# A change to a kernel

A Trainium2 kernel in raw Bass. Each change is traced through the code before it is run; then its result is given, and at the end why.

## The inputs

From the reference program:

~~~python
D_MODEL = 1024
BATCH = 1
SEQ = 512
DEPTH = 2
GRID_W = 64
CTX_LEN = 256
N_MIXERS = 2
N_ATTN_LAYERS = (DEPTH + N_MIXERS - 1) // N_MIXERS
N_GLA_LAYERS = DEPTH // N_MIXERS
RMS_EPS = 1e-6
ATTN_HEAD_DIM = 64
ATTN_HEADS = D_MODEL // ATTN_HEAD_DIM
ATTN_KV_HEADS = 4
ATTN_GROUP = ATTN_HEADS // ATTN_KV_HEADS
WINDOW = 128
ATTN_BLOCK = 128
ATTN_HALO = -(-WINDOW // ATTN_BLOCK) * ATTN_BLOCK
ROPE_THETA = 10000.0
ROPE_AXIS_DIM = ATTN_HEAD_DIM // 2
GLA_HEADS = 4
GLA_KEY_DIM = D_MODEL // 2 // GLA_HEADS
GLA_VAL_DIM = D_MODEL // GLA_HEADS
GLA_GATE_RANK = 16
GLA_GATE_NORM = 16.0
GLA_CHUNK = 64
N_EXPERTS = 16
N_GROUPS = 4
EXPERTS_PER_GROUP = N_EXPERTS // N_GROUPS
TOP_K = 2
D_EXPERT = D_MODEL // 2
MOE_BLOCK = 256
kernel_name = 'hybrid_swa_gla_grouped_moe_dit'
F32 = jnp.float32
_drawn_inputs = setup_inputs
def setup_inputs(seed: int = 0) -> dict:
    key = jax.random.key(seed)
    ks = jax.random.split(key, 23)
    def nrm(k, shape, scale):
        return jax.random.normal(k, shape, F32) * scale
    D = D_MODEL
    qkv_w = ATTN_HEADS * ATTN_HEAD_DIM + 2 * ATTN_KV_HEADS * ATTN_HEAD_DIM
    kd = GLA_HEADS * GLA_KEY_DIM
    vd = GLA_HEADS * GLA_VAL_DIM
    return {
        'x': nrm(ks[0], (BATCH, SEQ, D), 1.0),
        'c': nrm(ks[1], (BATCH, D), 1.0),
        'ctx': nrm(ks[2], (BATCH, CTX_LEN, D), 1.0),
        'c_ctx': nrm(ks[3], (D,), 1.0),
        'ada_w': nrm(ks[4], (DEPTH, D, 6 * D), 0.5 * D ** -0.5),
        'ada_b': nrm(ks[5], (DEPTH, 6 * D), 0.02),
        'norm_mix_g': 1.0 + nrm(ks[6], (DEPTH, D), 0.05),
        'norm_ffn_g': 1.0 + nrm(ks[7], (DEPTH, D), 0.05),
        'final_g': 1.0 + nrm(ks[8], (D,), 0.05),
        'attn_w_qkv': nrm(ks[9], (N_ATTN_LAYERS, D, qkv_w), D ** -0.5),
        'attn_w_o': nrm(ks[10], (N_ATTN_LAYERS, ATTN_HEADS * ATTN_HEAD_DIM, D), (ATTN_HEADS * ATTN_HEAD_DIM) ** -0.5),
        'attn_sinks': nrm(ks[11], (N_ATTN_LAYERS, ATTN_HEADS), 0.5),
        'gla_w_in': nrm(ks[12], (N_GLA_LAYERS, D, 2 * kd + 2 * vd), D ** -0.5),
        'gla_w_a1': nrm(ks[13], (N_GLA_LAYERS, 2, D, GLA_GATE_RANK), D ** -0.5),
        'gla_w_a2': nrm(ks[14], (N_GLA_LAYERS, 2, GLA_GATE_RANK, kd), GLA_GATE_RANK ** -0.5),
        'gla_b_a': nrm(ks[15], (N_GLA_LAYERS, 2, kd), 0.1),
        'gla_norm_g': 1.0 + nrm(ks[16], (N_GLA_LAYERS, GLA_VAL_DIM), 0.05),
        'gla_w_o': nrm(ks[17], (N_GLA_LAYERS, vd, D), vd ** -0.5),
        'router_w': nrm(ks[18], (D, N_EXPERTS), D ** -0.5),
        'router_b': nrm(ks[19], (N_EXPERTS,), 0.01),
        'moe_w_gate': nrm(ks[20], (DEPTH, N_EXPERTS, D, D_EXPERT), D ** -0.5),
        'moe_w_up': nrm(ks[21], (DEPTH, N_EXPERTS, D, D_EXPERT), D ** -0.5),
        'moe_w_down': nrm(ks[22], (DEPTH, N_EXPERTS, D_EXPERT, D), D_EXPERT ** -0.5),
    }
def setup_inputs(seed=0):
    import zlib
    import numpy as np
    out = dict(_drawn_inputs(seed))
    spreads = {}
    factors = {'attn_sinks': 8.0, 'gla_b_a': 3.99, 'gla_norm_g': 3.096}
    for name, (base, spread) in spreads.items():
        noise = np.random.default_rng([zlib.crc32(name.encode()), seed]).standard_normal(out[name].shape)
        drawn = base * np.exp(spread * noise) if base else spread * noise
        out[name] = __import__('jax').numpy.asarray(drawn.astype(out[name].dtype))
    for name, factor in factors.items():
        out[name] = (out[name] * factor).astype(out[name].dtype)
    return out
~~~

## The kernel

This version passes the check below. Parts that the changes do not touch are left out, as marked.

~~~python
from contextlib import ExitStack
import numpy as np
import concourse.bass as bass
from concourse import mybir
from concourse.alu_op_type import AluOpType as ALU
ACT = mybir.ActivationFunctionType
F32 = mybir.dt.float32
I32 = mybir.dt.int32
U32 = mybir.dt.uint32
AX = mybir.AxisListType.X
P = 128
D = 1024
KC = D // P
SEQ, CTX = 512, 256
NL, NX = SEQ // P, CTX // P
NT = NL + NX
GRID_W = 64
EPS = 1e-6
NEG = -1e30
PW = 512
RING = 3
HEADS, HD = 16, 64
HQ = 4
GH, GK, GV = 4, 128, 256
RANK = 16
SUB = 32
NE, NG, EPG = 16, 4, 4
# ... lines 28 to 59 left out
        self.arena, self.at, self.end = arena, at, end
# ... lines 61 to 72 left out
        self.eng, self.sem, self.n, self.base = eng, sem, 0, None
# ... lines 74 to 77 left out
def build(nc, a, out):
    with ExitStack() as ctx:
        sem = lambda name: ctx.enter_context(nc.semaphore(name))
        const_np, coff = constants()
        ncon = const_np.shape[1]
        ARENA = 53100
        arena = ctx.enter_context(nc.sbuf_tensor("arena", [P, ARENA], F32))
        slot_idx = ctx.enter_context(nc.sbuf_tensor("slot_idx", [P, NT * 2], U32))
        table_i = ctx.enter_context(nc.sbuf_tensor("table_i", [P, 32], I32))
        ps = [ctx.enter_context(nc.psum_tensor(f"bank{b}", [P, 512], F32)) for b in range(8)]
        mods = nc.dram_tensor("mods", [2, 2 * 6 * D], F32, kind="Internal").ap()
# ... lines 89 to 92 left out
        X = fixed.take(NT, D)
        rows0 = fixed.at
        rows = fixed.take(6, D)
        hT0 = fixed.at
        hT = fixed.take(KC, NT * P)
# ... lines 98 to 101 left out
        stat = fixed.take(256)
        R0 = fixed.at
        C = lambda k: con[:, coff[k][0]:coff[k][1]]
        ident, ones = C("ident"), C("ones")
        region = lambda at=R0, end=ARENA: Region(arena, at, end)
        ss, ms, rstd = stat[:, 0:32], stat[:, 32:64], stat[:, 64:96]
        r = region()
        hbuf = r.take(2, D)
        junk = r.take(D)
# ... lines 111 to 115 left out
        prob, probT = r.take(2, 640), r.take(2, 640)
# ... lines 117 to 120 left out
        o_tok = region(hT0, R0).take(NT, D)
        oT = qT
        wo_tmp = r.take(512)
        r = region()
        H = r.take(NT, D)
        xg = r.take(D)
        xT = r.take(KC, P)
        sil, hid, hidT, ysb = r.take(DE), r.take(DE), r.take(FC, P), r.take(D)
        comb = r.take(4, D)
        rw = r.take(KC, NE)
        rt = Region(arena, r.at, r.at + 96 * 10 + 200)
        sc, sel, posn, s1, s2, M, t96, t96b, slot = [rt.take(NT, NE) for _ in range(9)]
        gs, gpos, g1, gt = [rt.take(NT, NG) for _ in range(4)]
        c1, c2, slotf = rt.take(NT), rt.take(NT), rt.take(NT, 2)
        r.at = rt.at
# ... lines 136 to 142 stand in the diff
        zq = region(hb_at).take(2, 512)
        a2b = region(hb_at + 1024).take(2, 512)
        ktok, kTg, qTg, Vg, G = r.take(NT, 512), r.take(GH, SEQ), r.take(GH, SEQ), r.take(NT, D), r.take(NL, D)
        xc_at = RING * KC * PW + NL * D
# ... lines 147 to 153 left out
        r3 = region(hb_at, hb_at + 2048)
        qh1, qp = r3.take(SEQ), r3.take(SEQ)
        khat = r3.take(NT, P)
        S_tmp = r3.take(GV)
# ... lines 158 to 165 stand in the diff
        rsg = stat[:, 120:128]
        def ring_panel(slot):
            return ring[:, slot].rearrange("p (k n) -> p k n", k=KC)
        def panel(j):
            return ring_panel(j % RING)
# ... lines 171 to 184 left out
        J_WO0 = ADA + 3
        J_M0 = J_WO0 + 2
        J_GLA = J_M0 + 3
        J_WO1 = J_GLA + 6
        J_M1 = J_WO1 + 2
        consts_loaded, c_loaded, c_silu = sem("consts_loaded"), sem("c_loaded"), sem("c_silu")
        x_in, zeroed, zero_ready = sem("x_in"), sem("zeroed"), sem("zero_ready")
# ... lines 192 to 198 stand in the diff
        qkv_product, z_ready, qkv_turned, qkvT_copied = sem("qkv_product"), sem("z_ready"), sem("qkv_turned"), sem("qkvT_copied")
        scores_done, shift_ready, probs_ready = sem("scores_done"), sem("shift_ready"), sem("probs_ready")
        pa_turned, pb_turned, pa_copied, pb_copied = sem("pa_turned"), sem("pb_turned"), sem("pa_copied"), sem("pb_copied")
        pv_done, sinkarg_ready, sinkexp_ready, o_ready = sem("pv_done"), sem("sinkarg_ready"), sem("sinkexp_ready"), sem("o_ready")
        wo_product, wo_added = [sem("wo_product0"), sem("wo_product1")], [sem("wo_added0"), sem("wo_added1")]
        logits_done, gates_exp, picks_ready, ranks_done = sem("logits_done"), sem("gates_exp"), sem("picks_ready"), sem("ranks_done")
        table_ready, scattered = sem("table_ready"), sem("scattered")
# ... lines 206 to 208 left out
        gathered = [sem("gathered_a"), sem("gathered_b")]
        combined = sem("combined")
        a_product, a_copied, z_product, ln_ready, la_ready = sem("a_product"), sem("a_copied"), sem("z_product"), sem("ln_ready"), sem("la_ready")
        gla_product, gla_evac, gla_turned, glaT_copied, silu_g = sem("gla_product"), sem("gla_evac"), sem("gla_turned"), sem("glaT_copied"), sem("silu_g")
        b_done, b_copied, tails_done, tails_exp = sem("b_done"), sem("b_copied"), sem("tails_done"), sem("tails_exp")
        args_ready, exps_ready, kq_ready, khat_ready = sem("args_ready"), sem("exps_ready"), sem("kq_ready"), sem("khat_ready")
        s_done, s_masked, p_done, state_ready, og_done = sem("s_done"), sem("s_masked"), sem("p_done"), sem("state_ready"), sem("og_done")
        og_sq, og_rstd, og_ready = sem("og_sq"), sem("og_rstd"), sem("og_ready")
        out_stored, ones_row = sem("out_stored"), sem("ones_row")
        SMALL = {"sinks": 16, "router": (48, 144), "gla": 96, "grow1": 112}
        NORM = {"mix0": (list(range(NT)), 0), "ffn0": (list(range(NT)), 6), "mix1": (list(range(NT)), 12),
                "ffn1": (list(range(NL)), 18), "final": (list(range(NL)), 22)}
        TURN = {"mix0": 0, "wo0": 6, "ffn0": 12, "mix1": 18, "wo1": 24, "ffn1": 28}
        MODULE = {"mix0": (0, 0, "norm_mix_g"), "ffn0": (0, 3, "norm_ffn_g"), "mix1": (1, 0, "norm_mix_g"), "ffn1": (1, 3, "norm_ffn_g")}
        ROWSEQ = ["mix0", "ffn0", "mix1", "ffn1", "final"]
        gla_steps = ([(0, t) for t in range(NL)] + [(1, t) for t in range(NT)] + [(n, t) for n in (2, 3) for t in range(NT)]
                     + [(n, t) for n in (4, 5) for t in range(NL)])
        gla_last = [max(m for m, (n, _) in enumerate(gla_steps) if n == k) + 1 for k in range(6)]
        turn_of = {m: i for i, m in enumerate([m for m, (n, t) in enumerate(gla_steps) if n < 2 and t < NL])}
        phases = {}
        def barrier(eng):
            phases[eng.engine] = phases.get(eng.engine, 0) + 1
            eng.drain().then_inc(phase_end, 1)
            eng.wait_ge(phase_end, 4 * phases[eng.engine])
        def wait_panel(eng, j, extra=None):
# ... lines 234 to 237 left out
        def _(sp):
# ... lines 239 to 261 left out
            def experts(l, j0, first_waits, extra):
                s = L[l]
                wg = a["moe_w_gate"][l].rearrange("e (k p) n -> e p k n", p=P)
                wu = a["moe_w_up"][l].rearrange("e (k p) n -> e p k n", p=P)
                wd = a["moe_w_down"][l].rearrange("e (f p) n -> e p f n", p=P)
                for n, w in enumerate((wg, wu, wd)):
                    first_waits[n]()
                    load(j0 + n, w[0], FC if n == 2 else KC)
                sp.wait_ge(table_ready, l + 1)
                nblk = sp.value_load(table_i[0:1, 31:32], min_val=NE, max_val=NE + MAX_EXTRA)
                sp.wait_ge(scattered, 16 * 2 * (NT if l == 0 else NT + NL))
                sp.dma_start(xg, xbuf[0:P, :]).then_inc(s["x_loaded"], 16)
                with sp.Fori(1, nblk) as i:
                    e = sp.value_load(table_i[0:1, bass.ds(i, 1)], min_val=0, max_val=NE - 1)
                    sp.wait_ge(s["x_turned"], i)
                    sp.dma_start(xg, xbuf[bass.ds(i * P, P), :]).then_inc(s["x_loaded"], 16)
                    for n, (w, used) in enumerate(((wg, "gate_done"), (wu, "up_done"), (wd, "down_done"))):
                        sp.wait_ge(s[used], i)
                        src = w[bass.ds(e, 1)].rearrange("o p k n -> (o p) k n")
                        load(j0 + n, src, FC if n == 2 else KC)
                sp.wait_ge(s["x_turned"], nblk)
                sp.dma_start(xg, xbuf[bass.ds(nblk * P, P), :]).then_inc(s["x_loaded"], 16)
                return nblk
            n0 = experts(0, J_M0, [lambda: sp.wait_ge(qkv_product, 3 * NT), lambda: sp.wait_ge(wo_product[0], NT),
                                   lambda: sp.wait_ge(wo_product[0], 2 * NT)], None)
            for n in range(6):
                if n < 3:
                    sp.wait_ge(L[0][("gate_done", "up_done", "down_done")[n]], n0)
                else:
                    sp.wait_ge(gla_product, gla_last[n - 3])
                load(J_GLA + n, cols(a["gla_w_in"][0], n))
            for n in range(2):
                sp.wait_ge(gla_product, gla_last[3 + n])
                load(J_WO1 + n, cols(a["gla_w_o"][0], n))
            experts(1, J_M1, [lambda: sp.wait_ge(gla_product, gla_last[5]), lambda: sp.wait_ge(wo_product[1], NL),
                              lambda: sp.wait_ge(wo_product[1], 2 * NL)], n0)
            for t in range(NL):
                sp.wait_ge(normed, NORM["final"][1] + t + 1)
                sp.dma_start(out[t * P:(t + 1) * P, :], H[:, t]).then_inc(out_stored, 16)
            sp.wait_ge(out_stored, 16 * NL)
        @block.gpsimd
        def _(pool):
# ... lines 304 to 311 left out
            def store_mods(js):
                for j in js:
                    pool.wait_ge(mods_added, j + 1)
                    pool.dma_start(mods[:, j * PW:(j + 1) * PW], ada_out[0:2, j % 2]).then_inc(mods_stored[j % 2], 16)
# ... lines 316 to 318 left out
                    pool.wait_ge(mods_stored[k], 16 * (js[-1] + 1) // 2)
# ... lines 320 to 356 stand in the diff
                step(nc.gpsimd.tensor_tensor(stat[:, 130:131], C("one"), C("one"), ALU.mult))
                for t in range(T):
                    m = t + (0 if l == 0 else NT)
                    if t >= 2:
                        pool.wait_ge(combined, m - 1)
                    for c in range(2):
                        pool.indirect_dma_start(
# ... lines 364 to 386 stand in the diff
            small(gnrow, a["gla_norm_g"].to_broadcast([P, GV]))
# ... lines 388 to 391 left out
            for n in range(GH * NL):
                pool.wait_ge(og_sq, n + 1)
                step(nc.gpsimd.tensor_scalar(msg[:, n % 8:n % 8 + 1], ssg[:, n % 8:n % 8 + 1], 1.0 / GV, EPS, ALU.mult, ALU.add))
# ... lines 395 to 439 stand in the diff
                        nc.tensor.matmul(ps[5][:, t * NE:(t + 1) * NE], ones, M[:, t2], start=(t2 == 0), stop=False)
                    nc.tensor.matmul(ps[5][:, t * NE:(t + 1) * NE], C("before"), M[:, t], start=(t == 0), stop=True)
                mm = product(ps[6][:, 0:NE], lambda t: ones, lambda t: M[:, t], T)
                mm.then_inc(ranks_done, 1)
# ... lines 444 to 484 left out
            def ada_fold(j):
# ... lines 486 to 488 left out
                nc.tensor.matmul(ps[6 + j % 2][0:2, :], C("fold"), ada_sum, start=True, stop=True).then_inc(mods_product, 1)
            for j in range(ADA0 + 1):
                if j < ADA0:
                    ada_terms(j)
# ... lines 493 to 499 stand in the diff
                pe.wait_ge(z_ready, m + 1)
                if m >= 2:
                    pe.wait_ge(qkvT_copied, m - 1)
                for c in range(4 if n < 2 else 2):
                    mm = nc.tensor.transpose(ps[2 + m % 2][:, c * P:(c + 1) * P], zb[:, m % 2, c * P:(c + 1) * P], ident)
# ... lines 505 to 568 left out
            for u in range(U + 2):
# ... lines 570 to 572 left out
                    turn_probs(u - 1)
# ... lines 574 to 587 stand in the diff
                product(ps[2 * d][0:RANK, :], lambda k: wa1[:, k, d * RANK:(d + 1) * RANK], lambda k: hT[:, k, 0:SEQ])
                product(ps[2 * d + 1][0:RANK, 0:CTX], lambda k: wa1[:, k, d * RANK:(d + 1) * RANK],
                        lambda k: hT[:, k, SEQ:SEQ + CTX]).then_inc(a_product, 1)
# ... lines 591 to 619 left out
            for u in range(2 * GH):
# ... lines 621 to 651 left out
                if d == 1:
                    pe.wait_ge(s_masked, u + 1)
                    pe.wait_ge(state_ready, 5 * (u + 1))
                    for t in range(NL):
# ... lines 656 to 660 left out
                        for dd in range(2):
                            nc.tensor.matmul(o, qh[dd][:, t * P:(t + 1) * P], S[dd][:, t, :], start=(dd == 0), stop=False)
# ... lines 663 to 673 stand in the diff
            step = Steps(act, act_steps)
# ... lines 675 to 705 stand in the diff
                    return nc.scalar.copy(xT[:, 0:4, :], ps[0][:].rearrange("p (k n) -> p k n", k=4))
                act.wait_ge(s["x_turned"], 1)
                copy_xT().then_inc(s["xT_act"], 1)
                with act.Fori(0, nblk) as i:
                    act.wait_ge(s["gate_done"], i + 1)
                    nc.scalar.activation(sil, ps[2][:], ACT.Silu).then_inc(s["sil_ready"], 1)
                    act.wait_ge(s["x_turned"], i + 2)
                    copy_xT().then_inc(s["xT_act"], 1)
                    act.wait_ge(s["hid_turned"], i + 1)
                    nc.scalar.copy(hidT.rearrange("p f n -> p (f n)"), ps[4][:]).then_inc(s["hidT_ready"], 1)
                    act.wait_ge(s["down_done"], i + 1)
                    nc.scalar.copy(ysb[:, 0:512], ps[5][:]).then_inc(s["y0_ready"], 1)
                    act.wait_ge(s["y0_ready"], i + 1)
                    act.wait_ge(s["y1_ready"], i + 1)
# ... lines 720 to 725 stand in the diff
                    act.wait_ge(mods_product, j)
                nc.scalar.copy(ada_sum, ps[4 + j % 2][:]).then_inc(ada_copied, 1)
            for j in range(ADA0):
# ... lines 729 to 736 stand in the diff
                copy_ada(ADA0 + m)
                act.wait_ge(qkv_turned, m + 1)
                if n < 2:
                    ins = nc.scalar.copy(qT[:, 4 * n:4 * n + 4, t * P:(t + 1) * P], ps[2 + m % 2][:].rearrange("p (k n) -> p k n", k=4))
# ... lines 741 to 750 left out
            for u in range(U + 1):
# ... lines 752 to 769 left out
                if u >= 1:
# ... lines 771 to 776 left out
                    nc.scalar.copy(probT[:, v % 2, 0:na], ps[4][:, 0:na]).then_inc(pa_copied, 1)
                    if v % HQ == HQ - 1:
                        hh = v // HQ
                        sv = att[:, hh % 2]
# ... lines 781 to 791 stand in the diff
                act.wait_ge(a_product, d + 1)
                nc.scalar.copy(aT[0:RANK, d, 0:SEQ], ps[2 * d][0:RANK, :]).then_inc(a_copied, 1)
                nc.scalar.copy(aT[0:RANK, d, SEQ:SEQ + CTX], ps[2 * d + 1][0:RANK, 0:CTX]).then_inc(a_copied, 1)
# ... lines 795 to 813 left out
            for u in range(2 * GH):
# ... lines 815 to 838 left out
                if d == 1:
                    for t in range(NL):
# ... lines 841 to 843 left out
                            act.wait_ge(og_ready, k - 7)
# ... lines 845 to 854 stand in the diff
            dve.wait_ge(c_silu, 1)
            dve.wait_ge(consts_loaded, 16)
            step(nc.vector.tensor_scalar(csil, csil, 1.0, None, ALU.add))
# ... lines 858 to 862 left out
            def add_bias(j):
# ... lines 864 to 867 left out
                nc.vector.tensor_tensor(ada_out[0:2, j % 2], ps[6 + j % 2][0:2, :], ada_bias[0:2, j % 2], ALU.add).then_inc(mods_added, 1)
            for j in range(ADA0):
# ... lines 870 to 909 stand in the diff
                    step(nc.vector.tensor_tensor(pos[:, :, dl:4], pos[:, :, dl:4], g[:, :, 0:4 - dl], ALU.add))
                    step(nc.vector.tensor_tensor(pos[:, :, 0:4 - dl], pos[:, :, 0:4 - dl], g[:, :, 0:4 - dl], ALU.subtract))
            def route(l):
                T = NT if l == 0 else NL
# ... lines 914 to 972 left out
                for c, s in enumerate((s1, s2)):
                    step(tt(fl(t96), fl(slot), fl(s), ALU.mult))
                    step(nc.vector.tensor_reduce(slotf[:, 0:T, c], t96[:, 0:T], AX, ALU.add))
                nc.vector.tensor_copy(slot_idx[:, 0:2 * T], slotf[:, 0:T].rearrange("p a b -> p (a b)")).then_inc(table_ready, 1)
            def gt_(T):
                return gt[:, 0:2].rearrange("p a b -> p (a b)")[:, 0:T]
# ... lines 979 to 986 stand in the diff
                def copy_xT():
                    return nc.vector.tensor_copy(xT[:, 4:8, :], ps[1][:].rearrange("p (k n) -> p k n", k=4))
                dve.wait_ge(s["x_turned"], 1)
                copy_xT().then_inc(s["xT_dve"], 1)
                with dve.Fori(0, nblk) as i:
                    dve.wait_ge(s["sil_ready"], i + 1)
                    dve.wait_ge(s["up_done"], i + 1)
                    nc.vector.tensor_tensor(hid, sil, ps[3][:], ALU.mult).then_inc(s["hid_ready"], 1)
                    dve.wait_ge(s["x_turned"], i + 2)
# ... lines 996 to 1016 stand in the diff
# ... lines 1017 to 1019 left out
                dve.wait_ge(qkv_product, m + 1)
# ... lines 1021 to 1046 left out
            for u in range(U + 2):
# ... lines 1048 to 1078 left out
                if u >= 2 and (u - 2) % HQ == HQ - 1:
# ... lines 1080 to 1090 left out
                    half = HD * (gq % 2)
                    nc.vector.tensor_tensor(o_tok[:, tv, gq * 256:(gq + 1) * 256].rearrange("p (h d) -> p h d", h=HQ),
# ... lines 1093 to 1103 stand in the diff
                t, d = divmod(n, 2)
# ... lines 1105 to 1128 left out
            for u in range(2 * GH):
# ... lines 1130 to 1175 left out
                if d == 1:
                    for t in range(NL):
                        k = h * NL + t
                        dve.wait_ge(og_rstd, k + 1)
                        g = G[:, t, h * GV:(h + 1) * GV]
                        nc.vector.scalar_tensor_tensor(out=g, in0=ps[6 + k % 2][:, 0:GV], scalar=rsg[:, k % 8:k % 8 + 1], in1=g,
                                                       op0=ALU.mult, op1=ALU.mult).then_inc(og_ready, 1)
# ... lines 1183 to 1192 stand in the diff
    import concourse.bacc as bacc
# ... lines 1194 to 1206 left out
~~~

## The check

Each version is built for the chip and then run in the instruction-level simulator with its race detector on. The run must end, and the outputs must be finite and agree with the reference within bounds. A version can fail by a data race, a semaphore race, a deadlock, NaN or inf, wrong values, a read of memory that it has not written, or a refusal by the build. The simulator fills memory that was never written with NaN and refuses most reads of bytes that still belong to an earlier tile.

## Change 1, to the kernel above

~~~diff
--- before.py
+++ after.py
@@ -136,7 +136,6 @@
         cnt, ext, incl, t16, ovb, tab = [r.take(NE) for _ in range(5)] + [r.take(32)]
         big = r.take(MAX_EXTRA, NE)
         rbrow = r.take(NE)
-        junk2 = comb[:, 0]
         r = region()
         hb_at = r.at
         r.take(2, D)
@@ -158,8 +157,11 @@
         r4 = Region(arena, xc_at, xc_at + 2048)
         S = [r4.take(NL, GV) for _ in range(2)]
         qh, scT = [qh0, qh1], [scT0, scT1]
-        r5 = region(hT0, R0)
+        r5 = region(R0 + 9216, R0 + 15360)
         oTg, grow1, wo_tmp1 = r5.take(KC, SEQ), r5.take(D), r5.take(512)
+        gain = arena[:, R0:R0 + D]
+        junks = {"mix0": junk, "mix1": junk, "ffn0": probT.rearrange("p a b -> p (a b)")[:, 0:D],
+                 "ffn1": arena[:, R0 + 5120:R0 + 5120 + D], "final": xg}
         dec = stat[:, 96:104]
         ssg = stat[:, 104:112]
         msg = stat[:, 112:120]
@@ -192,7 +194,7 @@
         panel_loaded = [sem(f"panel_loaded{s}") for s in range(RING)]
         ada_partial, ada_copied, mods_product, mods_added = sem("ada_partial"), sem("ada_copied"), sem("mods_product"), sem("mods_added")
         mods_stored, bias_loaded = [sem("mods_stored0"), sem("mods_stored1")], [sem("bias_loaded0"), sem("bias_loaded1")]
-        rows_loaded, rows_ready, small_loaded = sem("rows_loaded"), sem("rows_ready"), sem("small_loaded")
+        rows_loaded, gates_loaded, small_loaded = sem("rows_loaded"), sem("gates_loaded"), sem("small_loaded")
         phase_end = sem("phase_end")
         sumsq_ready, rstd_ready, normed, h_turned, hT_copied = sem("sumsq_ready"), sem("rstd_ready"), sem("normed"), sem("h_turned"), sem("hT_copied")
         act_steps, dve_steps, pool_steps = sem("act_steps"), sem("dve_steps"), sem("pool_steps")
@@ -320,37 +322,47 @@
             load_bias(0)
             load_bias(1)
             store_mods(range(ADA0))
-            def row_loads(name, gates):
-                l, part, gain = MODULE[name]
+            def row_loads(name):
+                l, part, gain_in = MODULE[name]
                 for stream in range(2):
                     for n, q in enumerate((part + 1, part)):
                         src = mods[stream:stream + 1, (l * 6 + q) * D:(l * 6 + q + 1) * D]
                         pool.dma_start(rows[:, 2 * stream + n], src.to_broadcast([P, D])).then_inc(rows_loaded, 16)
-                gr = a[gain][l:l + 1, :].to_broadcast([P, D])
-                pool.dma_start(arena[:, hT0:hT0 + D], gr).then_inc(rows_loaded, 16)
-                if gates:
-                    for stream in range(2):
-                        src = mods[stream:stream + 1, (l * 6 + part + 2) * D:(l * 6 + part + 3) * D]
-                        pool.dma_start(rows[:, 4 + stream], src.to_broadcast([P, D])).then_inc(rows_loaded, 16)
-            def rstds(name):
-                tiles, q0 = NORM[name]
-                for q in range(q0, q0 + len(tiles)):
-                    pool.wait_ge(sumsq_ready, q + 1)
-                    step(nc.gpsimd.tensor_scalar(ms[:, q:q + 1], ss[:, q:q + 1], 1.0 / D, EPS, ALU.mult, ALU.add))
-                    nc.gpsimd.tensor_tensor(rstd[:, q:q + 1], ms[:, q:q + 1], C("neghalf"), ALU.pow).then_inc(rstd_ready, 1)
+                pool.dma_start(gain, a[gain_in][l:l + 1, :].to_broadcast([P, D])).then_inc(rows_loaded, 16)
+            def gate_loads(name):
+                l, part, _ = MODULE[name]
+                for stream in range(2):
+                    src = mods[stream:stream + 1, (l * 6 + part + 2) * D:(l * 6 + part + 3) * D]
+                    pool.dma_start(rows[:, 4 + stream], src.to_broadcast([P, D])).then_inc(gates_loaded, 16)
+            def rstd_tile(name, t):
+                q = NORM[name][1] + t
+                pool.wait_ge(sumsq_ready, q + 1)
+                step(nc.gpsimd.tensor_scalar(ms[:, q:q + 1], ss[:, q:q + 1], 1.0 / D, EPS, ALU.mult, ALU.add))
+                nc.gpsimd.tensor_tensor(rstd[:, q:q + 1], ms[:, q:q + 1], C("neghalf"), ALU.pow).then_inc(rstd_ready, 1)
             def small(dst, src):
                 pool.dma_start(dst, src).then_inc(small_loaded, 16)
             def experts(l):
                 T = NT if l == 0 else NL
+                pool.wait_ge(h_turned, TURN[f"wo{l}"] + T)
                 small(rw, a["router_w"].rearrange("(k p) e -> p k e", p=P))
                 small(rbrow, a["router_b"].unsqueeze(0).to_broadcast([P, NE]))
-                rstds(f"ffn{l}")
+                for t in range(T):
+                    rstd_tile(f"ffn{l}", t)
+                pool.wait_ge(wo_added[l], 2 * T)
+                gate_loads(f"ffn{l}")
                 pool.wait_ge(table_ready, l + 1)
                 for t in range(T):
                     for c in range(2):
                         pool.indirect_dma_start(
                             out=xbuf[:, :], out_offset=bass.IndirectOffsetOnAxis(ap=slot_idx[:, 2 * t + c:2 * t + c + 1], axis=0),
                             in_=H[:, t], in_offset=None).then_inc(scattered, 16)
+                barrier(pool)
+                nxt = "mix1" if l == 0 else "final"
+                pool.wait_ge(scattered, 16 * 2 * (NT if l == 0 else NT + NL))
+                if l == 0:
+                    row_loads("mix1")
+                else:
+                    pool.dma_start(rows[:, 0], a["final_g"].unsqueeze(0).to_broadcast([P, D])).then_inc(rows_loaded, 16)
                 barrier(pool)
                 nblk = pool.value_load(table_i[0:1, 31:32], min_val=NE, max_val=NE + MAX_EXTRA)
                 pool.wait_ge(L[l]["y_stored"], nblk * 16)
@@ -364,23 +376,25 @@
                             out=comb[:, 2 * (t % 2) + c], out_offset=None, in_=ybuf[:, :],
                             in_offset=bass.IndirectOffsetOnAxis(ap=slot_idx[:, 2 * t + c:2 * t + c + 1], axis=0)
                         ).then_inc(gathered[t % 2], 16)
-                barrier(pool)
+                    if t >= 2:
+                        rstd_tile(nxt, t - 2)
+                rstd_tile(nxt, T - 2)
+                rstd_tile(nxt, T - 1)
             barrier(pool)
-            row_loads("mix0", True)
+            row_loads("mix0")
+            gate_loads("mix0")
             step(nc.gpsimd.memset(kT, 0.0))
-            rstds("mix0")
+            for t in range(NT):
+                rstd_tile("mix0", t)
             barrier(pool)
             store_mods(range(ADA0, ADA))
             nc.gpsimd.memset(rows[:, 0], 0.0).then_inc(zero_ready, 1)
             small(sinkrow[:, 0:HEADS], a["attn_sinks"].to_broadcast([P, HEADS]))
             barrier(pool)
             barrier(pool)
-            barrier(pool)
             pool.wait_ge(zeroed, 16 * 2)
-            row_loads("ffn0", True)
+            row_loads("ffn0")
             experts(0)
-            row_loads("mix1", False)
-            rstds("mix1")
             barrier(pool)
             small(wa1, a["wa1"])
             small(a2b[0:RANK + 1], a["a2b"])
@@ -395,45 +409,50 @@
                 nc.gpsimd.tensor_tensor(rsg[:, n % 8:n % 8 + 1], msg[:, n % 8:n % 8 + 1], C("neghalf"), ALU.pow).then_inc(og_rstd, 1)
             barrier(pool)
             small(grow1, mods[0:1, (6 + 2) * D:(6 + 3) * D].to_broadcast([P, D]))
-            barrier(pool)
-            row_loads("ffn1", True)
+            row_loads("ffn1")
             experts(1)
-            pool.dma_start(rows[:, 0], a["final_g"].unsqueeze(0).to_broadcast([P, D])).then_inc(rows_loaded, 16)
-            rstds("final")
         @block.tensor
         def _(pe):
-            def turn_tiles(name, src, ready_sem, ready0, T):
-                for t in range(T):
-                    g = TURN[name] + t
-                    if ready_sem is not None:
-                        pe.wait_ge(ready_sem, ready0 + t + 1)
-                    if t >= 2:
-                        pe.wait_ge(hT_copied, g - 1)
-                    for k in range(KC):
-                        mm = nc.tensor.transpose(ps[2 * (t % 2) + k // 4][:, (k % 4) * P:(k % 4 + 1) * P],
-                                                 src(t)[:, k * P:(k + 1) * P], ident)
-                    mm.then_inc(h_turned, 1)
+            def turn_tile(name, src, t, ready=None):
+                g = TURN[name] + t
+                if ready is not None:
+                    pe.wait_ge(ready, NORM[name][1] + t + 1)
+                if g >= 2:
+                    pe.wait_ge(hT_copied, g - 1)
+                for k in range(KC):
+                    mm = nc.tensor.transpose(ps[2 * (g % 2) + k // 4][:, (k % 4) * P:(k % 4 + 1) * P],
+                                             src[:, k * P:(k + 1) * P], ident)
+                mm.then_inc(h_turned, 1)
             def product(bank, lhsT, rhs, n=KC):
                 for k in range(n):
                     mm = nc.tensor.matmul(bank, lhsT(k), rhs(k), start=(k == 0), stop=(k == n - 1))
                 return mm
-            def out_project(l, oTx, T, j0, extra):
+            def out_project(l, src, oTx, T, j0, extra):
+                for t in range(T):
+                    turn_tile(f"wo{l}", src[:, t], t)
                 for n in range(2):
                     wait_panel(pe, j0 + n, extra)
-                    for t in range(T):
-                        m = n * T + t
-                        if m >= 4:
-                            pe.wait_ge(wo_added[l], m - 3)
-                        product(ps[4 + m % 4][:], lambda k: oTx[:, k, t * P:(t + 1) * P],
-                                lambda k: panel(j0 + n)[:, k, :]).then_inc(wo_product[l], 1)
+                for t in range(T + 2):
+                    if t < T:
+                        pe.wait_ge(hT_copied, TURN[f"wo{l}"] + t + 1)
+                        for n in range(2):
+                            m = 2 * t + n
+                            if m >= 3:
+                                pe.wait_ge(wo_added[l], m - 2)
+                            product(ps[4 + m % 3][:], lambda k: oTx[:, k, t * P:(t + 1) * P],
+                                    lambda k: panel(j0 + n)[:, k, :]).then_inc(wo_product[l], 1)
+                    if 1 <= t <= T:
+                        turn_tile(f"ffn{l}", H[:, t - 1], t - 1, normed)
+                    if t >= 2:
+                        v = t - 2
+                        if v == 0:
+                            pe.wait_ge(small_loaded, SMALL["router"][l])
+                        pe.wait_ge(hT_copied, TURN[f"ffn{l}"] + v + 1)
+                        mm = product(ps[7][:, v * NE:(v + 1) * NE], lambda k: hT[:, k, v * P:(v + 1) * P], lambda k: rw[:, k, :])
+                mm.then_inc(logits_done, 1)
             def experts(l, j0, extra):
                 T = NT if l == 0 else NL
                 s = L[l]
-                pe.wait_ge(small_loaded, SMALL["router"][l])
-                pe.wait_ge(hT_copied, TURN[f"ffn{l}"] + T)
-                for t in range(T):
-                    mm = product(ps[4][:, t * NE:(t + 1) * NE], lambda k: hT[:, k, t * P:(t + 1) * P], lambda k: rw[:, k, :])
-                mm.then_inc(logits_done, 1)
                 pe.wait_ge(picks_ready, l + 1)
                 for t in range(T):
                     for t2 in range(t):
@@ -493,7 +512,8 @@
                 if j >= 1:
                     ada_fold(j - 1)
             barrier(pe)
-            turn_tiles("mix0", lambda t: hbuf[:, t % 2], normed, NORM["mix0"][1], NT)
+            for t in range(NT):
+                turn_tile("mix0", hbuf[:, t % 2], t, normed)
             barrier(pe)
             def turn_z(m):
                 n = m // NT
@@ -574,14 +594,11 @@
                 if u >= 2:
                     values(u - 2)
             barrier(pe)
-            turn_tiles("wo0", lambda t: o_tok[:, t], None, 0, NT)
-            pe.wait_ge(hT_copied, TURN["wo0"] + NT)
-            out_project(0, oT, NT, J_WO0, None)
-            barrier(pe)
-            turn_tiles("ffn0", lambda t: H[:, t], normed, NORM["ffn0"][1], NT)
+            out_project(0, o_tok, oT, NT, J_WO0, None)
             n0 = experts(0, J_M0, None)
             extra = n0 * 16 - 16
-            turn_tiles("mix1", lambda t: hbuf[:, t % 2], normed, NORM["mix1"][1], NT)
+            for t in range(NT):
+                turn_tile("mix1", hbuf[:, t % 2], t, normed)
             barrier(pe)
             pe.wait_ge(small_loaded, SMALL["gla"])
             for d in range(2):
@@ -663,11 +680,7 @@
                             mm = nc.tensor.matmul(o, scT[dd][:, t, :], v, start=False, stop=(dd == 1))
                         mm.then_inc(og_done, 1)
             barrier(pe)
-            turn_tiles("wo1", lambda t: G[:, t], None, 0, NL)
-            pe.wait_ge(hT_copied, TURN["wo1"] + NL)
-            out_project(1, oTg, NL, J_WO1, extra)
-            barrier(pe)
-            turn_tiles("ffn1", lambda t: H[:, t], normed, NORM["ffn1"][1], NL)
+            out_project(1, G, oTg, NL, J_WO1, extra)
             experts(1, J_M1, extra)
         @block.scalar
         def _(act):
@@ -675,31 +688,29 @@
             act.wait_ge(c_loaded, 16)
             act.wait_ge(consts_loaded, 16)
             nc.scalar.activation(csil, cT, ACT.Exp, scale=-1.0).then_inc(c_silu, 1)
-            def squares(name):
-                tiles, q0 = NORM[name]
-                jk = junk if name.startswith("mix") else junk2
-                for t in tiles:
-                    q = q0 + t
-                    nc.scalar.activation(jk, X[:, t], ACT.Square, accum_out=ss[:, q:q + 1]).then_inc(sumsq_ready, 1)
-                    act.wait_ge(sumsq_ready, q + 1)
-            def copy_turned(name, dst, T):
-                for t in range(T):
-                    g = TURN[name] + t
-                    act.wait_ge(h_turned, g + 1)
-                    for half in range(2):
-                        ins = nc.scalar.copy(dst[:, 4 * half:4 * half + 4, t * P:(t + 1) * P],
-                                             ps[2 * (t % 2) + half][:].rearrange("p (k n) -> p k n", k=4))
-                        if half:
-                            ins.then_inc(hT_copied, 1)
-                        else:
-                            step(ins)
+            def square_tile(name, t):
+                q = NORM[name][1] + t
+                nc.scalar.activation(junks[name], X[:, t], ACT.Square, accum_out=ss[:, q:q + 1]).then_inc(sumsq_ready, 1)
+                act.wait_ge(sumsq_ready, q + 1)
+            def copy_turned(name, dst, t):
+                g = TURN[name] + t
+                act.wait_ge(h_turned, g + 1)
+                step(nc.scalar.copy(dst[:, 0:4, t * P:(t + 1) * P], ps[2 * (g % 2)][:].rearrange("p (k n) -> p k n", k=4)))
+                nc.scalar.copy(dst[:, 4:8, t * P:(t + 1) * P],
+                               ps[2 * (g % 2) + 1][:].rearrange("p (k n) -> p k n", k=4)).then_inc(hT_copied, 1)
             def experts(l):
                 s = L[l]
-                squares(f"ffn{l}")
-                copy_turned(f"ffn{l}", hT, NT if l == 0 else NL)
                 T = NT if l == 0 else NL
+                for t in range(T):
+                    copy_turned(f"wo{l}", oT if l == 0 else oTg, t)
+                for t in range(T + 1):
+                    if t < T:
+                        act.wait_ge(wo_added[l], 2 * (t + 1))
+                        square_tile(f"ffn{l}", t)
+                    if t >= 1:
+                        copy_turned(f"ffn{l}", hT, t - 1)
                 act.wait_ge(logits_done, l + 1)
-                nc.scalar.activation(sc[:, 0:T].rearrange("p a b -> p (a b)"), ps[4][:, 0:T * NE], ACT.Exp, scale=-1.0).then_inc(gates_exp, 1)
+                nc.scalar.activation(sc[:, 0:T].rearrange("p a b -> p (a b)"), ps[7][:, 0:T * NE], ACT.Exp, scale=-1.0).then_inc(gates_exp, 1)
                 barrier(act)
                 nblk = act.value_load(table_i[0:1, 31:32], min_val=NE, max_val=NE + MAX_EXTRA)
                 def copy_xT():
@@ -720,6 +731,14 @@
                     act.dma_start(ybuf[bass.ds(i * P, P), :], ysb).then_inc(s["y_stored"], 16)
                     act.wait_ge(s["y_stored"], i * 16 + 16)
                 barrier(act)
+                nxt = "mix1" if l == 0 else "final"
+                for t in range(T):
+                    act.wait_ge(combined, t + 1 + (0 if l == 0 else NT))
+                    square_tile(nxt, t)
+                    if l == 0 and t >= 1:
+                        copy_turned("mix1", hT, t - 1)
+                if l == 0:
+                    copy_turned("mix1", hT, T - 1)
             def copy_ada(j):
                 act.wait_ge(ada_partial, j + 1)
                 if j >= 1:
@@ -729,8 +748,10 @@
                 copy_ada(j)
             barrier(act)
             act.wait_ge(x_in, 16 * NT)
-            squares("mix0")
-            copy_turned("mix0", hT, NT)
+            for t in range(NT):
+                square_tile("mix0", t)
+            for t in range(NT):
+                copy_turned("mix0", hT, t)
             barrier(act)
             for m in range(3 * NT):
                 n, t = divmod(m, NT)
@@ -781,11 +802,7 @@
                         act.wait_ge(sinkarg_ready, hh + 1)
                         nc.scalar.activation(sv[:, 32:32 + HQ], sv[:, 32:32 + HQ], ACT.Exp).then_inc(sinkexp_ready, 1)
             barrier(act)
-            copy_turned("wo0", oT, NT)
-            barrier(act)
             experts(0)
-            squares("mix1")
-            copy_turned("mix1", hT, NT)
             barrier(act)
             act.wait_ge(ones_row, 1)
             for d in range(2):
@@ -845,10 +862,7 @@
                         nc.scalar.activation(S[1][:, t, :], ps[6 + k % 2][:, 0:GV], ACT.Square, accum_out=ssg[:, k % 8:k % 8 + 1]).then_inc(og_sq, 1)
                         act.wait_ge(og_sq, k + 1)
             barrier(act)
-            copy_turned("wo1", oTg, NL)
-            barrier(act)
             experts(1)
-            squares("final")
         @block.vector
         def _(dve):
             step = Steps(dve, dve_steps)
@@ -870,40 +884,41 @@
                 add_bias(j)
             barrier(dve)
             rowcount = [0]
-            def prepare_rows(name, gates):
-                rowcount[0] += 5 + 2 * gates
+            def prepare_rows(name):
+                rowcount[0] += 5
                 dve.wait_ge(rows_loaded, 16 * rowcount[0])
                 for stream in range(2):
                     step(nc.vector.scalar_tensor_tensor(out=rows[:, 2 * stream], in0=rows[:, 2 * stream], scalar=1.0,
-                                                        in1=arena[:, hT0:hT0 + D], op0=ALU.add, op1=ALU.mult))
-                nc.vector.memset(stat[:, 128:129], 0.0).then_inc(rows_ready, 1)
-            def norms(name):
-                tiles, q0 = NORM[name]
-                for t in tiles:
-                    q = q0 + t
-                    st = 0 if t < NL else 1
-                    dve.wait_ge(rstd_ready, q + 1)
-                    if name.startswith("mix"):
-                        if t >= 2:
-                            dve.wait_ge(h_turned, TURN[name] + t - 1)
-                        h = hbuf[:, t % 2]
+                                                        in1=gain, op0=ALU.add, op1=ALU.mult))
+            def norm_tile(name, t):
+                q = NORM[name][1] + t
+                st = 0 if t < NL else 1
+                dve.wait_ge(rstd_ready, q + 1)
+                if name == "final":
+                    nc.vector.scalar_tensor_tensor(out=H[:, t], in0=X[:, t], scalar=rstd[:, q:q + 1], in1=rows[:, 0],
+                                                   op0=ALU.mult, op1=ALU.mult).then_inc(normed, 1)
+                    return
+                h = H[:, t]
+                if name.startswith("mix"):
+                    h = hbuf[:, t % 2]
+                    if t >= 2:
+                        dve.wait_ge(h_turned, TURN[name] + t - 1)
+                step(nc.vector.scalar_tensor_tensor(out=h, in0=X[:, t], scalar=rstd[:, q:q + 1], in1=rows[:, 2 * st],
+                                                    op0=ALU.mult, op1=ALU.mult))
+                nc.vector.tensor_tensor(h, h, rows[:, 2 * st + 1], ALU.add).then_inc(normed, 1)
+            def out_project(l, T, grow, tmp):
+                for t in range(T + 1):
+                    for n in range(2 if t < T else 0):
+                        m = 2 * t + n
+                        dve.wait_ge(wo_product[l], m + 1)
+                        step(nc.vector.tensor_tensor(tmp, ps[4 + m % 3][:], grow(t)[:, n * 512:(n + 1) * 512], ALU.mult))
+                        xs = X[:, t, n * 512:(n + 1) * 512]
+                        nc.vector.tensor_tensor(xs, xs, tmp, ALU.add).then_inc(wo_added[l], 1)
+                        dve.wait_ge(wo_added[l], m + 1)
+                    if t == 0:
+                        prepare_rows(f"ffn{l}")
                     else:
-                        h = H[:, t]
-                    if name == "final":
-                        nc.vector.scalar_tensor_tensor(out=h, in0=X[:, t], scalar=rstd[:, q:q + 1], in1=rows[:, 0],
-                                                       op0=ALU.mult, op1=ALU.mult).then_inc(normed, 1)
-                        continue
-                    step(nc.vector.scalar_tensor_tensor(out=h, in0=X[:, t], scalar=rstd[:, q:q + 1], in1=rows[:, 2 * st],
-                                                        op0=ALU.mult, op1=ALU.mult))
-                    nc.vector.tensor_tensor(h, h, rows[:, 2 * st + 1], ALU.add).then_inc(normed, 1)
-            def out_project(l, T, grow, tmp):
-                for m in range(2 * T):
-                    n, t = divmod(m, T)
-                    dve.wait_ge(wo_product[l], m + 1)
-                    step(nc.vector.tensor_tensor(tmp, ps[4 + m % 4][:], grow(t)[:, n * 512:(n + 1) * 512], ALU.mult))
-                    xs = X[:, t, n * 512:(n + 1) * 512]
-                    nc.vector.tensor_tensor(xs, xs, tmp, ALU.add).then_inc(wo_added[l], 1)
-                    dve.wait_ge(wo_added[l], m + 1)
+                        norm_tile(f"ffn{l}", t - 1)
             def places(pos, s, g):
                 for dl in (1, 2, 3):
                     step(nc.vector.tensor_tensor(g[:, :, 0:4 - dl], s[:, :, 0:4 - dl], s[:, :, dl:4], ALU.is_ge))
@@ -979,8 +994,6 @@
             def experts(l):
                 s = L[l]
                 T = NT if l == 0 else NL
-                prepare_rows(f"ffn{l}", True)
-                norms(f"ffn{l}")
                 route(l)
                 barrier(dve)
                 nblk = dve.value_load(table_i[0:1, 31:32], min_val=NE, max_val=NE + MAX_EXTRA)
@@ -996,21 +1009,30 @@
                     copy_xT().then_inc(s["xT_dve"], 1)
                     dve.wait_ge(s["down_done"], i + 1)
                     nc.vector.tensor_copy(ysb[:, 512:1024], ps[6][:]).then_inc(s["y1_ready"], 1)
-                for t in range(T):
-                    m = t + (0 if l == 0 else NT)
-                    base = 0 if l == 0 else 3 * 32
-                    dve.wait_ge(gathered[t % 2], base + 32 * (t // 2 + 1))
-                    ya, yb = comb[:, 2 * (t % 2)], comb[:, 2 * (t % 2) + 1]
-                    grow = rows[:, 4 if t < NL else 5]
-                    step(nc.vector.tensor_scalar(ya, ya, c1[:, t:t + 1], None, ALU.mult))
-                    step(nc.vector.scalar_tensor_tensor(out=ya, in0=yb, scalar=c2[:, t:t + 1], in1=ya, op0=ALU.mult, op1=ALU.add))
-                    step(nc.vector.tensor_tensor(ya, ya, grow, ALU.mult))
-                    nc.vector.tensor_tensor(X[:, t], X[:, t], ya, ALU.add).then_inc(combined, 1)
-                    dve.wait_ge(combined, m + 1)
                 barrier(dve)
+                dve.wait_ge(gates_loaded, 32 * (l + 2))
+                if l == 0:
+                    prepare_rows("mix1")
+                else:
+                    dve.wait_ge(rows_loaded, 16 * (rowcount[0] + 1))
+                for t in range(T + 1):
+                    if t < T:
+                        m = t + (0 if l == 0 else NT)
+                        base = 0 if l == 0 else 3 * 32
+                        dve.wait_ge(gathered[t % 2], base + 32 * (t // 2 + 1))
+                        ya, yb = comb[:, 2 * (t % 2)], comb[:, 2 * (t % 2) + 1]
+                        grow = rows[:, 4 if t < NL else 5]
+                        step(nc.vector.tensor_scalar(ya, ya, c1[:, t:t + 1], None, ALU.mult))
+                        step(nc.vector.scalar_tensor_tensor(out=ya, in0=yb, scalar=c2[:, t:t + 1], in1=ya, op0=ALU.mult, op1=ALU.add))
+                        step(nc.vector.tensor_tensor(ya, ya, grow, ALU.mult))
+                        nc.vector.tensor_tensor(X[:, t], X[:, t], ya, ALU.add).then_inc(combined, 1)
+                        dve.wait_ge(combined, m + 1)
+                    if t >= 1:
+                        norm_tile("mix1" if l == 0 else "final", t - 1)
             dve.wait_ge(x_in, 16 * NT)
-            prepare_rows("mix0", True)
-            norms("mix0")
+            prepare_rows("mix0")
+            for t in range(NT):
+                norm_tile("mix0", t)
             barrier(dve)
             for m in range(3 * NT):
                 n, t = divmod(m, NT)
@@ -1093,11 +1115,9 @@
                                             ps[6 + hh % 2][:].rearrange("p (h d) -> p h d", h=HQ)[:, :, half:half + HD],
                                             sv[:, 48:48 + HQ].unsqueeze(2).to_broadcast([P, HQ, HD]), ALU.mult).then_inc(o_ready, 1)
             barrier(dve)
+            dve.wait_ge(gates_loaded, 32)
             out_project(0, NT, lambda t: rows[:, 4 if t < NL else 5], wo_tmp)
-            barrier(dve)
             experts(0)
-            prepare_rows("mix1", False)
-            norms("mix1")
             barrier(dve)
             nc.vector.memset(aT[0:32], 1.0).then_inc(ones_row, 1)
             for n in range(2 * NT):
@@ -1183,10 +1203,7 @@
             barrier(dve)
             dve.wait_ge(small_loaded, SMALL["grow1"])
             out_project(1, NL, lambda t: grow1, wo_tmp1)
-            barrier(dve)
             experts(1)
-            dve.wait_ge(rows_loaded, 16 * (rowcount[0] + 1))
-            norms("final")
 _INS = ["x", "ctx", "ada_w", "ada_b", "norm_mix_g", "norm_ffn_g", "final_g", "attn_w_qkv", "attn_w_o", "attn_sinks",
         "gla_w_in", "gla_norm_g", "gla_w_o", "router_w", "router_b", "moe_w_gate", "moe_w_up", "moe_w_down"]
 def kernel(**inputs):
~~~

### Trace

**Step 1. Hunks in order.**
- `junk2` goes.
- `r5` moves from `hT0` to `R0+9216..R0+15360`. `gain` becomes `arena[R0:R0+D]`, and `junks` is one buffer per norm.
- `rows_ready` gives way to `gates_loaded`.
- Pool: `row_loads` and `gate_loads` are split, and `rstd_tile` is per tile. Router loads now wait only on `h_turned`. There is a new barrier after the scatters, and rstds sit between the gathers. The barriers after the out projection go.
- PE: turn banks go by `g%2`. `out_project` interleaves wo products (banks 4..6), ffn turns (banks 0..3) and logits (bank 7).
- ACT: squares and copies per tile; gates read `ps[7]`; mix1/final squares follow each combine.
- DVE: `prepare_rows`, `norm_tile` and the adds are interleaved; combine and next norm are interleaved behind a barrier.

**Step 2. Barrier counts.** Up to the out projection, Pool runs four: after ada, after mix0, then two more after the sink load. PE's printed barriers are after ada, after mix0 and after attention, with one in an omitted stretch. The same single barrier is removed from each engine after wo0. Inside `experts`, ACT and DVE each have two (after routing, after the block loop). Pool has two (after the scatters, then after row loads). PE's are in omitted lines, unchanged by the diff. Before the change the counts were also two each, so the counts still agree.

**Step 3. Does the out projection deadlock?** T=6.
- t=0: PE issues m=0,1. DVE adds both, then `prepare_rows("ffn0")` waits `rows_loaded` 16*10=160, which Pool issued without waiting on DVE.
- t=1: m=2 is free and m=3 waits `wo_added`≥1. DVE adds tile 1, then `norm_tile(0)` waits for rstd 0. ACT squares tile 0 at `wo_added`≥2 and Pool follows. PE turns ffn tile 0 (g=12) after `normed` and `hT_copied`≥11.
- t=2: m=4,5 wait 2 and 3. PE turns tile 1 (g=13) with `hT_copied`≥12. Then v=0 waits 13, which ACT gives after squaring tile 1 at `wo_added`≥4, already met.
- t=7: only v=5 remains, with `hT_copied`≥18, and ACT's t=6 trip copies it.

No cycle appears.

**Step 4. PSUM banks.** Product m uses bank `4+m%3`. The previous user m-3 is drained at `wo_added`≥m-2, which is exactly the wait. Logits use bank 7, which no other engine touches before `logits_done`. Each logits group is complete before the next start, so clearing bits loses nothing under the Trainium skill's PSUM page. Turn g reuses the banks of g-2 and waits `hT_copied`≥g-1. Across wo0 (6..11), ffn0 (12..17), mix1 (18..23), wo1 (24..27) and ffn1 (28..31), ACT copies in the same g order.

**Step 5. Gathers against norms.** Layer 0:
- Pool t=2 waits `combined`≥1, gathers into slot 0, then takes rstd 0.
- DVE t=1 combines tile 1, then norm 0 waits for that rstd. ACT's square 0 needs `combined`≥1.
- Pool t=5 gives rstd 3, and the tail gives 4 and 5. DVE t=5 combines tile 5 before norm 4.
- `hbuf` reuse at t=2 waits `h_turned`≥19.

In layer 1, `combined` offsets start at 6 and `final` q at 22. The latter agrees with SP's store wait.

**Step 6. Who owns `gain`?** In ffn0 it shares `H[:,0]`. `prepare_rows` reads it at t=0 under `step`, and H is first written at t=1 by the same engine. For mix1, Pool waits for all `scattered` before overwriting it. `rows[:,0..3]` were last read before that barrier. In layer 0, `rows[:,4:6]` get ffn gates only after `wo_added`≥2T, the last read of the old gates.

**Step 7. Layer 1 space.** Offsets from R0: skip 2048, `ktok` to 5120, `kTg` to 7168, `qTg` to 9216, `Vg` to 15360, `G` to 19456. So `r5` covers `Vg`, dead after GLA, and uses 4096+1024+512=5632, ending at 14848. `rw` starts at 6144+1024+1024+512+512+512+1024+4096=14848, so they touch without overlap. Router data reaches into `G`, and `h_turned`≥28 means G has been read. The ffn1 junk at 5120..6144 misses H (4096) and `r5`.

**Step 8. Layer 0 space.** H (0..6144) is now written while `oT`, which is `qT`, is still read. The placement of `qT` and `probT` rests on omitted lines, so overlap with H or with `rbrow` cannot be settled.

**Step 9. DMA counts on shared semaphores.** `gates_loaded`: 32, 64, 96. Each later pair is issued after `wo_added`, hence after DVE's earlier wait. `rows_loaded`: 80, 160, 240, 320, 336, each group issued past a barrier that follows DVE's previous wait. Both are sound.

`small_loaded`: sinks 16, router 48, gla 96, grow1 112, router 144. Can the wait for 112 be met by something other than grow1? DVE has `dve.wait_ge(small_loaded, SMALL["grow1"])` immediately before `out_project(1, ...)`. Pool now runs `small(grow1, ...)`, `row_loads("ffn1")`, then in `experts(1)` `pool.wait_ge(h_turned, TURN["wo1"] + T)`, i.e. 28, then `small(rw, ...)` and `small(rbrow, ...)`. Formerly a barrier stood between grow1 and these, and DVE reached it only after its 112 wait.

**Step 10. Does `h_turned`≥28 order it indirectly?** The four wo1 turns are the first thing PE does after the barrier. They read G and wait only on `hT_copied`, which ACT raises from `h_turned`. Neither engine waits on `small_loaded`, `wo_product` or DVE there. Pool waits on no DMA completion of grow1. So with the count at 96, grow1 and `rw` can both be in flight. 96 plus increments from `rw` reaches 112 while `grow1` has not fully landed. The Trainium skill's DMA page warns of exactly this: two DMAs in flight sharing one semaphore fill each other's counts, and neither queue nor engine orders them. DVE would then multiply by a partial `grow1`.

**Step 11. The same pattern elsewhere.** In layer 0, `rw` follows sinks (16), whose consumer waits in attention, before a barrier. The gla group's waiters, PE and DVE at 96, precede the barrier before grow1. Only the grow1 wait is exposed.

**Step 12. Weighing.** The barriers, bank rotation and interleaves hold. The unseen layer 0 placement leaves some chance of an earlier data race. The removed barrier before `experts(1)` leaves the 112 wait satisfiable by the router loads, an ordering gap present in the program on every schedule. The forecast is a report of a semaphore race on `small_loaded`.

Verdict before the run: it fails with a semaphore race (chance of passing: 12 in 100).

### Result

The version failed with a data race.

~~~text
RaceCondition: Single-core race (core 0)
READ(arena) without proper synchronization with prior op WRITE(arena) that updates panel_loaded0 to 176, but this READ only waited on panel_loaded0 >= 160. The prior op is SDMA packets on HWDGE queue of SP (qSPDynamicHW) engines 0,1,2,3,4,5,6,7,8,9,10,11,12,13,14,15 (#34 on engine 0).
Prior Instruction I-116 :  SP DMACopy wait:S[wo_product0]>=6 out=[dt.float32@arena_set:[[53100, 128], [512, 8], [1, 512]]] in=[dt.float32@in_moe_w_up_set:[[512, 128], [65536, 8], [1, 512]]] queue=qSPDynamicHW mode=Copy oob_is_err=True cce_op=AluOpType.bypass single_packet=False ant_dge_precooked=True  update:S[panel_loaded0]+=16
Current Instruction I-3018 :  PE Matmult wait:S[wo_added0]>=4 out=[dt.float32@bank4_set:[[512, 128], [1, 512]]] in=[dt.float32@arena_set:[[53100, 128], [1, 512]], dt.float32@arena_set+38741:[[53100, 128], [1, 128]]] start_tensor_calc=True stop_tensor_calc=False tile_size=(128, 128) tile_position=(0, 0) 
~~~

## Trying a fix

The current instruction, a PE matmul waiting `wo_added0` >= 4, is m=6: tile 3, n=0. Prior SP load I-116 refills that slot at `wo_product0` >= 6, the `wo_product[0], NT` wait for J_M0+1, which shares J_WO0's slot. The old loop finished panel 0 in NT products. The new `m = 2 * t + n` alternates panels, so m=0..5 covers only three tiles; panel 0 is last read at m=10, count 11. The repair must hold SP until 2*NT-1; the second panel's 2*NT wait already suffices. Layer 1 has the same slip: NL becomes 2*NL-1. Steps 9 and 10 also left 112 on `small_loaded` reachable by router loads, so Pool waits the earlier total, 16 or 112, before issuing them.

~~~diff
--- before.py
+++ after.py
@@ -285,5 +285,5 @@
                 sp.dma_start(xg, xbuf[bass.ds(nblk * P, P), :]).then_inc(s["x_loaded"], 16)
                 return nblk
-            n0 = experts(0, J_M0, [lambda: sp.wait_ge(qkv_product, 3 * NT), lambda: sp.wait_ge(wo_product[0], NT),
+            n0 = experts(0, J_M0, [lambda: sp.wait_ge(qkv_product, 3 * NT), lambda: sp.wait_ge(wo_product[0], 2 * NT - 1),
                                    lambda: sp.wait_ge(wo_product[0], 2 * NT)], None)
             for n in range(6):
@@ -296,5 +296,5 @@
                 sp.wait_ge(gla_product, gla_last[3 + n])
                 load(J_WO1 + n, cols(a["gla_w_o"][0], n))
-            experts(1, J_M1, [lambda: sp.wait_ge(gla_product, gla_last[5]), lambda: sp.wait_ge(wo_product[1], NL),
+            experts(1, J_M1, [lambda: sp.wait_ge(gla_product, gla_last[5]), lambda: sp.wait_ge(wo_product[1], 2 * NL - 1),
                               lambda: sp.wait_ge(wo_product[1], 2 * NL)], n0)
             for t in range(NL):
@@ -345,4 +345,5 @@
                 T = NT if l == 0 else NL
                 pool.wait_ge(h_turned, TURN[f"wo{l}"] + T)
+                pool.wait_ge(small_loaded, SMALL["router"][l] - 32)
                 small(rw, a["router_w"].rearrange("(k p) e -> p k e", p=P))
                 small(rbrow, a["router_b"].unsqueeze(0).to_broadcast([P, NE]))
~~~

Counts 11 and 7 follow the last read of each first panel, and no product needs the refill, so SP's longer wait closes no cycle. Pool's waits, 16 and 112, are met by loads it has already issued, and they put the router increments after the grow1 increment. The main risk is a second fault behind the first, in the layer 0 placement that rests on left-out lines or in the new gather and norm interleave. A pass is somewhat more likely than not. Chance of passing: 66 in 100.

The patched version passed the check.

The run confirms the patch under the simulator's detector; the patched version was not run on a chip. It cures the panel race at the earliest safe counts, 11 and 7, and keeps the new order. The `small_loaded` hunk gives up the overlap of the router loads with `grow1` in layer 1; in layer 0 it is not needed if the wait for the sinks stands before a barrier, as step 11 says; that line is left out of the print. No run tested that hunk or the layer 1 count alone.

## Why change 1 failed

The deciding rule comes from the code: a ring slot may be reloaded only after its last reader, and a count proves that only for the order in which the products are issued. Before the change, `m = n * T + t` made `NT` that proof.

A chip would be harmed, since the Trainium skill's architecture page calls unsynchronised access to the same memory a real hazard, and PE may multiply by expert weights.

The trace in hindsight. Step 5 looked at SP's store wait, but no step visited SP's waits on `wo_product`. Step 3 ran the new order for deadlock and step 4 for banks. Step 12 then held that the "interleaves hold", without checking what a count of `wo_product` still proved. The block with these waits was untouched by the diff, and step 1 followed only changed hunks.

The second fault, steps 9 and 10, stands on the printed code, though no run reported it. The removed barrier had protected it. The patched version has Pool wait for 112 before the router loads, so their increments are ordered after those that DVE's wait counts. Step 12 ranked this fault first, as the panel race was never looked for.

To carry over. When a change swaps the loop order behind a counted semaphore, list every wait on that semaphore on every engine, unchanged ones included, and recompute which reads and writes each count now proves finished.
